# A change to a kernel

A Trainium2 kernel in raw Bass. Each change is traced through the code before it is run; then its result is given, and at the end why.

## The inputs

From the reference program:

~~~python
D_MODEL = 1024
BATCH = 1
SEQ = 512
DEPTH = 2
DEC_BATCH = 8
DEC_SEQ = 1
PAST_LEN = 4096
PAGE_SIZE = 128
DN_HEADS = 4
DN_DK = 128
DN_DV = 128
CONV_W = 4
DN_CHUNK = 64
ATT_HEADS = 8
KV_HEADS = 2
HEAD_DIM = 64
IDX_HEADS = 4
IDX_DIM = 64
TOPK_MAX = 256
ROPE_THETA = 500000.0
ROT_FRACTION = 4
Q_BLOCK = 128
MEM_LEN = 256
MEM_HEADS = 4
MEM_HEAD_DIM = 128
N_KEYS = 128
N_EXPERTS = N_KEYS * N_KEYS
PEER_HEADS = 8
PEER_QDIM = 256
PEER_TOPK = 16
PEER_BLOCK = 128
NORM_EPS = 1e-6
DN_QK_W = DN_HEADS * DN_DK
DN_V_W = DN_HEADS * DN_DV
CONV_DIM = 2 * DN_QK_W + DN_V_W
ATT_Q_W = ATT_HEADS * HEAD_DIM
ATT_KV_W = KV_HEADS * HEAD_DIM
IDX_Q_W = IDX_HEADS * IDX_DIM
MEM_W = MEM_HEADS * MEM_HEAD_DIM
IN_SPLITS = (CONV_DIM, DN_V_W, DN_HEADS, DN_HEADS, ATT_Q_W, ATT_KV_W, ATT_KV_W, IDX_Q_W, IDX_DIM, IDX_HEADS, D_MODEL, D_MODEL)
N_IN = CONV_DIM + DN_V_W + 2 * DN_HEADS + ATT_Q_W + 2 * ATT_KV_W + IDX_Q_W + IDX_DIM + IDX_HEADS + 2 * D_MODEL
F32 = jnp.float32
~~~

The reference program's inputs, by name, type and shape:

~~~text
x_prompt: float32 [1, 512, 1024]
x_sample: float32 [8, 1, 1024]
cache_k: float32 [320, 128, 2, 2, 64]
cache_v: float32 [320, 128, 2, 2, 64]
cache_kidx: float32 [320, 128, 2, 64]
state_conv: float32 [2, 8, 3, 1536]
state_delta: float32 [2, 8, 4, 128, 128]
cache_mem_k: float32 [2, 8, 256, 4, 128]
cache_mem_v: float32 [2, 8, 256, 4, 128]
page_table: int32 [8, 32]
mem_prompt: float32 [1, 256, 1024]
norm_mix: float32 [2, 1024]
w_in: float32 [2, 1024, 5196]
dn_conv_w: float32 [2, 4, 1536]
dn_a_log: float32 [2, 4]
dn_dt_bias: float32 [2, 4]
dn_norm: float32 [2, 128]
w_dn_up: float32 [2, 512, 1024]
w_att_up: float32 [2, 512, 1024]
w_o: float32 [2, 1024, 1024]
norm_mem_q: float32 [2, 1024]
norm_mem_kv: float32 [2, 1024]
w_mq: float32 [2, 1024, 512]
w_mk: float32 [2, 1024, 512]
w_mv: float32 [2, 1024, 512]
w_mo: float32 [2, 512, 1024]
norm_ffn: float32 [2, 1024]
peer_wq: float32 [2, 1024, 2048]
peer_keys: float32 [2, 8, 2, 128, 128]
peer_u: float32 [2, 16384, 1024]
peer_v: float32 [2, 16384, 1024]
norm_final: float32 [1024]
~~~

## The kernel

This version passes the check below. Parts that the changes do not touch are left out, as marked.

~~~python
from contextlib import contextmanager, ExitStack
import numpy as np
# ... lines 3 to 8 stand in the diff
ACT = mybir.ActivationFunctionType
AX = mybir.AxisListType
ds = bass.ds
P = 128
D = 1024
KD = D // P
T = 512
B = 8
DEPTH = 2
TT = T // P
NT = TT + 1
TOK = T + B
TOKP = NT * P
PAST, PAGE = 4096, 128
PAGES = PAST // PAGE
H, DK = 4, 128
CONV = 3 * H * DK
CC = CONV // P
CW = 4
AH, KV, HD = 8, 2, 64
IH, ID = 4, 64
ROT = HD // 4
HALF = ROT // 2
# ... lines 32 to 45 left out
N_IN = C_G + 2 * D
# ... lines 47 to 109 left out
def norm_transposed(g, src, tiles, gains, dst):
    nc = g.nc
    with ExitStack() as ctx:
        gain = ctx.enter_context(g.buffer("gain", [P, 1, KD], FP32))
        sq = ctx.enter_context(g.buffer("sq", [P, D], FP32))
        ss = ctx.enter_context(g.buffer("ss", [P, 4], FP32))
        xn = ctx.enter_context(g.buffer("xn", [P, D], FP32))
        with stage(g, "gain_in") as (block, gain_in):
            @block.sync
            def _(sp):
                sp.dma_start(gain[:], gains, allow_slow_non_contiguous=True).then_inc(gain_in, 16)
                sp.wait_ge(gain_in, 16)
        with nc.Fori(0, tiles) as i:
            with stage(g, "squared", "rooted", "vec", "turned") as (block, squared, rooted, vec, turned):
                x = src[:, ds(i, 1), :].rearrange("p a n -> p (a n)")
                @block.scalar
                def _(act):
                    nc.scalar.activation(sq[:], x, ACT.Square, accum_out=ss[:, 0:1]).then_inc(squared, 1)
                    act.wait_ge(vec, 1)
                    nc.scalar.activation(ss[:, 2:3], ss[:, 1:2], ACT.Sqrt).then_inc(rooted, 1)
                @block.vector
                def _(dve):
                    step = in_order(dve, vec)
                    dve.wait_ge(squared, 1)
                    step(nc.vector.tensor_scalar(ss[:, 1:2], ss[:, 0:1], 1.0 / D, EPS, ALU.mult, ALU.add))
# ... lines 135 to 143 left out
                def _(pe):
                    pe.wait_ge(vec, 3)
                    for k in range(KD):
# ... lines 147 to 149 left out
def linear(g, name, weights, nk, nw, chunks, groups, only=None):
    nc = g.nc
    count = len(groups(0, g.wb[:, 0]))
# ... lines 153 to 159 left out
    with stage(g, name + "_w0", name + "_w1", "v_full", "a_full", "v_free", "a_free") as (
            block, w0, w1, v_full, a_full, v_free, a_free):
        w_in = (w0, w1)
        def wbuf(u):
            return g.wb[:, u].rearrange("p k n -> p (k n)")[:, 0:nk * nw].rearrange("p (k n) -> p k n", k=nk)
        @block.sync
        def _(sp):
            for u in range(2):
                sp.dma_start(wbuf(u), weights(u)).then_inc(w_in[u], 16)
            if chunks > 2:
                with sp.Fori(1, chunks // 2) as it:
                    for u in range(2):
# ... lines 172 to 174 left out
                        else:
                            sp.wait_ge(a_full, (it - 1) * n_a + len(through) - sum(through))
                        sp.dma_start(wbuf(u), weights(it * 2 + u)).then_inc(w_in[u], 16)
        @block.tensor
        def _(pe):
            with pe.Fori(0, chunks // 2) as it:
                at_v = at_a = 0
                for u in range(2):
                    pe.wait_ge(w_in[u], it * 16 + 16)
                    for n, (parts, _) in enumerate(groups(it * 2 + u, wbuf(u))):
# ... lines 185 to 187 left out
                        else:
                            slot, full, free, total, at = 2 + at_a % 2, a_full, a_free, n_a, at_a
                            at_a += 1
                        pe.wait_ge(free, it * total + (at + 1))
                        for side, (lhs, rhs, rows, width) in enumerate(parts):
                            for k in range(nk):
                                last = nc.tensor.matmul(g.ps[0:rows, slot + 4 * side, 0:width], lhs(k), rhs(k),
                                                        start=(k == 0), stop=(k == nk - 1))
                        last.then_inc(full, 1)
        def drain(eng, mine, full, free, total, first, kind):
            eng.sem_inc(free, 2)
            with eng.Fori(0, chunks // 2) as it:
                at = 0
                for u in range(2):
                    for n, (parts, evac) in enumerate(groups(it * 2 + u, wbuf(u))):
                        if to_vector[u * count + n] != mine:
                            continue
                        slot = first + at % 2
# ... lines 206 to 212 left out
            def _(dve):
                drain(dve, True, v_full, v_free, n_v, 0, "vector")
        if n_a:
            @block.scalar
            def _(act):
                drain(act, False, a_full, a_free, n_a, 2, "scalar")
def copy(g, kind, dst, src):
    if kind == "vector":
        return g.nc.vector.tensor_copy(dst, src)
    return g.nc.scalar.copy(dst, src)
# ... lines 223 to 231 left out
def channel_major(g, name, weights, rhs, nk, nw, chunks, evac, only=None, side=True, width=T):
    def groups(j, w):
        out = []
        for m in range(nw // P):
            parts = [(lambda k, m=m: w[:, k, m * P:(m + 1) * P], lambda k: rhs[:, k, 0:width], P, width)]
            if side:
                parts.append((lambda k, m=m: w[:, k, m * P:(m + 1) * P], lambda k: rhs[:, k, T:TOK], P, B))
# ... lines 239 to 241 left out
def convolution(g, l, d, conv):
    nc = g.nc
    S0 = CW - 1 + T
    with ExitStack() as ctx:
# ... lines 246 to 248 left out
        sig = ctx.enter_context(g.buffer("sig", [P, CC, TOK], FP32))
# ... lines 250 to 252 left out
            def _(sp):
                sp.dma_start(past[:], d["state_conv"].rearrange("l b w c -> (l b w) c")
                             [ds(l * (B * (CW - 1)), B * (CW - 1)), :]).then_inc(past_in, 16)
                sp.dma_start(taps[:].rearrange("p w c -> p (w c)"),
                             d["dn_conv_w"].rearrange("l w (c p) -> p l (w c)", p=P)[:, ds(l, 1), :]
                             .rearrange("p l x -> p (l x)"), allow_slow_non_contiguous=True).then_inc(past_in, 16)
            @block.tensor
            def _(pe):
                pe.wait_ge(past_in, 32)
                for c in range(CC):
                    last = nc.tensor.transpose(g.ps[:, 0, c * 24:(c + 1) * 24], past[:, c * P:(c + 1) * P],
                                               g.ident[0:24, 0:24])
                last.then_inc(turned, 1)
            @block.vector
            def _(dve):
                nc.vector.memset(cin[:, :, 0:CW - 1], 0.0)
                dve.wait_ge(turned, 1)
                ps = g.ps[:, 0, 0:CC * 24].rearrange("p (c b w) -> p c b w", c=CC, w=CW - 1)
                for w in range(CW - 1):
                    nc.vector.tensor_copy(win[:, :, :, w], ps[:, :, :, w])
        def evac(kind, c, main, side):
            copy(g, kind, cin[:, ds(c, 1), CW - 1:S0].rearrange("p a n -> p (a n)"), main)
            return copy(g, kind, win[:, ds(c, 1), :, CW - 1].rearrange("p a b -> p (a b)"), side)
        channel_major(g, "conv", weight_rows(d["w_in"], l, 0, KD, 0, 384), g.ht, KD, 384, 4, evac)
        with stage(g, "stored", "vec", "squashed") as (block, stored, vec, squashed):
# ... lines 278 to 289 left out
            def _(dve):
                step = in_order(dve, vec)
                for c in range(CC):
                    def srcs(w):
                        return (cin[:, c, w:w + T], win[:, c, :, w])
                    for part, lo, hi in ((0, 0, T), (1, T, TOK)):
# ... lines 296 to 302 left out
            def _(act):
                for c in range(CC):
                    act.wait_ge(vec, 2 * CW * (c + 1))
                    nc.scalar.activation(sig[:, c, :], conv[:, c, :], ACT.Sigmoid).then_inc(squashed, 1)
def delta_features(g, l, d, conv, kn, vn, gb):
    nc = g.nc
    gg, beta = gb[:, :, 0:H], gb[:, :, H:2 * H]
    with ExitStack() as ctx:
# ... lines 311 to 315 left out
        with stage(g, "squared", "summed", "epsed", "rooted", "vec") as (block, squared, summed, epsed, rooted, vec):
# ... lines 317 to 336 left out
            def _(dve):
                step = in_order(dve, vec)
                for c in range(2 * H):
                    dve.wait_ge(summed, c + 1)
                    nc.vector.tensor_scalar(rt[:, c % 2, 0:T], g.ps[:, c % 2, :], EPS, None, ALU.add)
                    nc.vector.tensor_scalar(rt[:, c % 2, T:TOK], g.ps[:, 2 + c % 2, 0:B], EPS, None,
                                            ALU.add).then_inc(epsed, 1)
# ... lines 344 to 354 left out
            def _(sp):
                for n, v in enumerate((d["dn_a_log"], d["dn_dt_bias"])):
                    sp.dma_start(par[:, n, :], v[ds(l, 1), :].to_broadcast([P, H])).then_inc(par_in, 16)
# ... lines 358 to 395 left out
def delta_prompt(g, l, d, conv, kn, vn, gb, o_all):
    nc = g.nc
    W = H * P
    with ExitStack() as ctx:
        def sb(name, shape=(P, H, P)):
            return ctx.enter_context(g.buffer(name, list(shape), FP32))
        qk = sb("qk", (P, 2 * H, P))
        kc = sb("kc")
        S, gbc, d1, e1, e2, low, lowT, lev, M, MT, Pm, aq, r, vnew, vs, t1 = (
            sb(n) for n in ("S", "gbc", "d1", "e1", "e2", "low", "lowT", "lev", "M", "MT", "Pm", "aq", "r", "vnew", "vs", "t1"))
# ... lines 406 to 417 left out
            def _(dve):
                nc.vector.memset(S[:], 0.0)
        with nc.Fori(0, TT) as c:
# ... lines 421 to 425 left out
            with stage(g, "vec", "grams", "sums", "exps", "level_p", "level_m", "state_read", "solved",
# ... lines 427 to 452 left out
                    step(nc.vector.tensor_tensor(low[:], low[:], mask(g.strict), ALU.mult), "low")
# ... lines 454 to 478 left out
                def _(act):
                    nc.scalar.copy(qk[:], conv[:, 0:2 * H, ds(c * P, P)])
                    nc.scalar.copy(kc[:], kn[:, ds(c, 1), :, :].rearrange("p a h n -> p (a h) n")).then_inc(fetched, 1)
# ... lines 482 to 519 left out
            def _(sp):
                sp.dma_start(d["p_delta"].rearrange("l b h k v -> k (l b) h v")[:, ds(l, 1), :, :]
                             .rearrange("k a h v -> k (a h) v"), S[:]).then_inc(stored, 16)
                sp.wait_ge(stored, 16)
def delta_sample(g, l, d, conv, gb, o_all):
    nc = g.nc
    N = B * H
    with ExitStack() as ctx:
        def sb(name, *shape):
            return ctx.enter_context(g.buffer(name, shape, FP32))
        S = sb("states", P, N, DK)
        ud = sb("u_blocks", N, N, DK)
        rows = sb("rows", N, 2, P)
# ... lines 533 to 560 left out
            def _(act):
                act.wait_ge(ab_in, 16)
                nc.scalar.activation(eg[:], ab[:, :, 0:H], ACT.Exp)
                nc.scalar.copy(bb[:], ab[:, :, H:2 * H])
            @block.vector
            def _(dve):
                nc.vector.memset(o_all[:, TT, :, :], 0.0)
                nc.vector.tensor_copy(kq[:].rearrange("p (b h) x -> p b h x", b=B)[:, :, :, 0], cols(H))
                nc.vector.tensor_copy(kq[:].rearrange("p (b h) x -> p b h x", b=B)[:, :, :, 1], cols(0))
                nc.vector.tensor_copy(bh(vv[:]), cols(2 * H))
# ... lines 571 to 615 left out
            def _(sp):
                sp.wait_ge(vec, 10 + N // 4)
                sp.dma_start(d["s_delta"].rearrange("l b h k v -> k (l b h) v")[:, ds(l * N, N), :], S[:]).then_inc(stored, 16)
                sp.wait_ge(stored, 16)
# ... lines 620 to 631 left out
        def _(act):
            for t in range(tiles):
                act.wait_ge(turned, t + 1)
                nc.scalar.copy(dst[:, :, t * P:(t + 1) * P],
                               g.ps[:, t % 2, :].rearrange("p (k n) -> p k n", k=4)).then_inc(copied, 1)
# ... lines 637 to 640 left out
        def sb(name, *shape):
            return ctx.enter_context(g.buffer(name, shape, FP32))
# ... lines 643 to 645 left out
        of = o_all[:].rearrange("p t h v -> p (t h) v")
# ... lines 647 to 649 left out
            def _(sp):
                sp.dma_start(gain[:], d["dn_norm"][ds(l, 1), :].to_broadcast([P, DK])).then_inc(gain_in, 16)
# ... lines 652 to 666 left out
            def _(act):
                act.wait_ge(vec, 3)
                nc.scalar.activation(ss[:, 2, :], ss[:, 1, :], ACT.Sqrt).then_inc(act_done, 1)
                nc.scalar.activation(sq[:], g.nat[:, :, 0:H * DK], ACT.Sigmoid).then_inc(act_done, 1)
# ... lines 671 to 703 left out
def sparse_prompt(g, l, d, oat):
    nc = g.nc
    with ExitStack() as ctx:
        def sb(name, *shape):
            return ctx.enter_context(g.buffer(name, shape, FP32))
# ... lines 709 to 713 left out
            def _(pe):
                for n, c0 in enumerate((N_K, N_K + HD, N_KI)):
                    for t in range(TT):
                        last = nc.tensor.transpose(g.ps[0:HD, n, t * P:(t + 1) * P], g.nat[:, t, c0:c0 + HD], g.ident)
                    last.then_inc(turned, 1)
            @block.vector
            def _(dve):
                for n, dst in enumerate((kT[:, 0, :], kT[:, 1, :], kiT[:])):
                    dve.wait_ge(turned, n + 1)
                    nc.vector.tensor_copy(dst, g.ps[0:HD, n, :])
        with ExitStack() as inner:
# ... lines 725 to 741 left out
            with nc.Fori(0, TT) as qt:
                with stage(g, "fetched", "turned", "back", "scored", "relued", "vec", "multiplied", "shifted", "exped",
# ... lines 744 to 747 left out
                    def _(act):
# ... lines 749 to 756 left out
                        nc.scalar.copy(qiT[:].rearrange("p h n -> p (h n)"), g.ps[0:ID, 2, :]).then_inc(back, 1)
# ... lines 758 to 768 left out
                    def _(pe):
# ... lines 770 to 776 left out
                        pe.wait_ge(back, 1)
# ... lines 778 to 839 left out
def softmax_rows(g, rows, width, s, small, sem_names=("vec", "exped")):
    nc = g.nc
    with stage(g, *sem_names) as (block, vec, exped):
        @block.vector
        def _(dve):
            step = in_order(dve, vec)
            step(nc.vector.tensor_reduce(small[0:rows, 0:1], s[:], AX.X, ALU.max, negate=True))
            dve.wait_ge(exped, 1)
            step(nc.vector.reciprocal(small[0:rows, 2:3], small[0:rows, 1:2]))
            nc.vector.tensor_scalar(s[:], s[:], small[0:rows, 2:3], None, ALU.mult)
        @block.scalar
        def _(act):
            act.wait_ge(vec, 1)
            nc.scalar.activation(s[:], s[:], ACT.Exp, bias=small[0:rows, 0:1],
                                 accum_out=small[0:rows, 1:2]).then_inc(exped, 1)
def sparse_sample(g, l, d, oat):
    nc = g.nc
    GRP = 4
    NG = PAGES // GRP
    HALVES = TOPK_S // P
    KEYS = PAST + 8
    with ExitStack() as ctx:
        def sb(name, *shape, dt=FP32):
            return ctx.enter_context(g.buffer(name, shape, dt))
        qb = sb("qb", P, B * (B + 1) * AH)
        score = sb("score", B, KEYS)
        rows = sb("addresses", P, HALVES, B, dt=I32)
# ... lines 867 to 872 left out
        with ExitStack() as inner:
# ... lines 874 to 885 left out
                def _(sp):
                    sp.dma_start(g.scratch_w, g.nat[0:B, TT, N_WI:N_WI + IH]).then_inc(w_out, 16)
                    sp.dma_start(g.scratch_kv, g.nat[0:B, TT, N_K:N_K + 2 * KV * HD]).then_inc(w_out, 16)
                    sp.wait_ge(w_out, 32)
                    sp.dma_start(wcol[:], g.scratch_w.rearrange("b (h a) -> (b h) a", a=1)).then_inc(w_in, 16)
# ... lines 891 to 922 left out
            with stage(g, "ki_in0", "ki_in1", "turned", "back", "dotted", "relued", "weighed", "kept") as (
# ... lines 924 to 944 left out
                def _(pe):
                    with pe.Fori(0, NG // 2) as it:
                        for u in range(2):
                            pe.wait_ge(ki_in[u], it * (16 * B * GRP) + 16 * B * GRP)
                            def dots(b):
                                pe.wait_ge(back, it * (2 * B) + (u * B + b + 1))
# ... lines 951 to 968 left out
                def _(act):
                    with act.Fori(0, NG // 2) as it:
                        for n in range(2 * B):
                            act.wait_ge(turned, it * (2 * B) + (n + 1))
                            nc.scalar.copy(kiT[:, n % 2].rearrange("p a s -> p (a s)"),
                                           g.ps[:, n % 2, 0:GRP * P // 2]).then_inc(back, 1)
                @block.vector
                def _(dve):
                    with dve.Fori(0, NG // 2) as it:
                        for u in range(2):
# ... lines 979 to 986 left out
                            nc.vector.tensor_scalar(score[:, ds((it * 2 + u) * (GRP * P), GRP * P)], g.ps[0:B, 2 + u, :],
                                                    0.0, None, ALU.add).then_inc(kept, 1)
# ... lines 989 to 1027 left out
                def _(sp):
                    sp.dma_start(pti[:], d["page_table"].rearrange("(a b) n -> a (b n)", a=1).to_broadcast([P, B * PAGES])
                                 ).then_inc(table_in, 16)
                @block.tensor
                def _(pe):
                    for x in range(HALVES):
                        last = nc.tensor.transpose(g.ps[:, 0, x * B:(x + 1) * B], pos[:, x * P:(x + 1) * P], g.ident[0:B, 0:B])
                    last.then_inc(turned, 1)
# ... lines 1036 to 1056 left out
        with ExitStack() as inner:
# ... lines 1058 to 1068 left out
            with stage(g, "new_in", "vec") as (block, new_in, vec):
                @block.gpsimd
                def _(pool):
                    for x in range(HALVES):
                        for b in range(B):
                            for dst, src in ((ks, d["cache_k"]), (vs, d["cache_v"])):
                                nc.gpsimd.indirect_dma_start(
                                    dst[:, b, x, :], None, src.rearrange("n s l k e -> (n s l) (k e)"),
                                    bass.IndirectOffsetOnAxis(rows[:, x, b:b + 1], 0)).then_inc(g.gathered, 16)
                @block.sync
                def _(sp):
                    sp.dma_start(new[:].rearrange("p b a e -> p (b a e)"),
                                 g.scratch_kv.rearrange("(a b) x -> a (b x)", a=1).to_broadcast([P, B * 2 * KV * HD])
                                 ).then_inc(new_in, 16)
# ... lines 1083 to 1095 left out
            with stage(g, "turned", "back", "multiplied") as (block, turned, back, multiplied):
                @block.tensor
                def _(pe):
                    def dots(n):
                        pe.wait_ge(back, n + 1)
# ... lines 1101 to 1114 left out
                def _(act):
                    for n in range(B // 2):
                        act.wait_ge(turned, n + 1)
                        nc.scalar.copy(ksT[:, n % 2, :], g.ps[:, n % 2, :]).then_inc(back, 1)
# ... lines 1119 to 1121 left out
            with stage(g, "turned", "back", "out_ready") as (block, turned, back, out_ready):
                @block.tensor
                def _(pe):
# ... lines 1125 to 1128 left out
                    pe.wait_ge(back, 1)
# ... lines 1130 to 1139 left out
                def _(dve):
                    dve.wait_ge(turned, 1)
                    nc.vector.tensor_copy(pT[:].rearrange("p x n -> p (x n)"), g.ps[:, 0, 0:HALVES * B * AH]).then_inc(back, 1)
# ... lines 1143 to 1155 left out
        for w, src, first in ((d["w_dn_up"], ot, 0), (d["w_att_up"], oat, KD)):
# ... lines 1157 to 1163 left out
            def _(dve):
                nc.vector.memset(g.ht[:, :, TOK:TOKP], 0.0)
                nc.vector.tensor_tensor(g.ht[:, :, 0:TOK], gate[:, 0:KD, :], gate[:, KD:2 * KD, :], ALU.add)
    token_major(g, "w_o", weight_rows(d["w_o"], l, 0, KD, 0, 512), g.ht, KD, 512, 2,
                lambda kind, t, j, ps: add_to_x(g, t, j, ps), only="vector")
def add_to_x(g, t, j, ps, w=512):
    x = g.x[:, t, ds(j * w, w)]
    return g.nc.vector.tensor_tensor(x, x, ps, ALU.add)
def memory(g, l, d):
    nc = g.nc
    N = B * MH
    with ExitStack() as ctx:
        def sb(name, *shape, dt=FP32):
            return ctx.enter_context(g.buffer(name, shape, dt))
# ... lines 1178 to 1184 left out
                def _(sp):
                    sp.dma_start(mem[:], d["mem_prompt"][0].rearrange("(t p) n -> p t n", p=P)).then_inc(mem_in, 16)
                    sp.wait_ge(mem_in, 16)
# ... lines 1188 to 1193 left out
                def _(sp):
                    for out, src in ((d["p_mem_k"], mk), (d["p_mem_v"], mv)):
                        sp.dma_start(out.rearrange("l b (t p) h e -> p (l b) t (h e)", p=P)[:, ds(l, 1), :, :]
                                     .rearrange("p a t n -> p (a t) n"), src[:]).then_inc(stored, 16)
                    sp.wait_ge(stored, 32)
# ... lines 1199 to 1209 left out
            def _(pe):
                for h in range(MH):
                    for t in range(MT_):
                        last = nc.tensor.transpose(g.ps[:, h, t * P:(t + 1) * P], mk[:, t, h * MD:(h + 1) * MD], g.ident)
                last.then_inc(turned, 1)
            @block.scalar
            def _(act):
                act.wait_ge(turned, 1)
                nc.scalar.copy(mkT[:], g.ps[:, 0:MH, 0:MEM])
        with ExitStack() as inner:
# ... lines 1220 to 1225 left out
            with stage(g, "multiplied", "maxed", "exped", "turned", "back", "ready", "rows_out", "inverted",
# ... lines 1227 to 1230 left out
                def _(pe):
# ... lines 1232 to 1237 left out
                    for i in range(NI):
# ... lines 1239 to 1241 left out
                        if i >= 2:
                            pe.wait_ge(back, i - 1)
# ... lines 1244 to 1246 left out
                        pe.wait_ge(back, i + 1)
# ... lines 1248 to 1271 left out
                def _(act):
                    for i in range(NI):
# ... lines 1274 to 1281 left out
                        nc.scalar.copy(pT[:, i % 2, :, :].rearrange("p k n -> p (k n)"), g.ps[:, 2 + i % 2, 0:MEM]).then_inc(back, 1)
# ... lines 1283 to 1286 left out
def memory_sample(g, l, d, qT, omT):
    nc = g.nc
    N = B * MH
    with ExitStack() as ctx:
        def sb(name, *shape, dt=FP32):
            return ctx.enter_context(g.buffer(name, shape, dt))
# ... lines 1293 to 1300 left out
        with stage(g, "vec") as (block, vec):
            @block.vector
            def _(dve):
                step = in_order(dve, vec)
                step(nc.vector.memset(qz[:], 0.0))
                step(nc.vector.tensor_copy(
                    qz[:].rearrange("p (b h x) -> p b h x", b=B, h=MH)[:, :, :, 0],
                    qT[:, :, T:TOK].rearrange("p h b -> p b h")))
                nc.vector.memset(omT[:, :, TOK:TOKP], 0.0)
        with stage(g, "k_in0", "k_in1", "turned", "back", "multiplied") as (block, k_in0, k_in1, turned, back, multiplied):
            k_in = (k_in0, k_in1)
            @block.sync
            def _(sp):
                for b in range(B):
                    if b >= 2:
                        sp.wait_ge(turned, (b - 1) * MT_)
                    sp.dma_start(kin[:, b % 2], tk[:, ds(l * B + b, 1), :, :].rearrange("p a t n -> p (a t) n")
                                 ).then_inc(k_in[b % 2], 16)
            @block.tensor
            def _(pe):
                def dots(b):
                    pe.wait_ge(back, (b + 1) * MT_)
# ... lines 1323 to 1338 left out
            def _(act):
                for b in range(B):
                    for t in range(MT_):
                        act.wait_ge(turned, b * MT_ + t + 1)
                        nc.scalar.copy(kT[:, b % 2, :, t * P:(t + 1) * P],
                                       g.ps[:, 2 * (b % 2) + t, :].rearrange("p (h m) -> p h m", h=MH)).then_inc(back, 1)
# ... lines 1345 to 1347 left out
        with stage(g, "k_in0", "k_in1", "turned", "back", "ready") as (block, k_in0, k_in1, turned, back, ready):
            k_in = (k_in0, k_in1)
            @block.sync
            def _(sp):
                for b in range(B):
                    if b >= 2:
                        sp.wait_ge(ready, b - 1)
                    sp.dma_start(kin[:, b % 2], tv[:, ds(l * B + b, 1), :, :].rearrange("p a t n -> p (a t) n")
                                 ).then_inc(k_in[b % 2], 16)
            @block.tensor
            def _(pe):
# ... lines 1359 to 1361 left out
                pe.wait_ge(back, 1)
# ... lines 1363 to 1371 left out
            def _(dve):
                dve.wait_ge(turned, 1)
                nc.vector.tensor_copy(pT[:].rearrange("p t n -> p (t n)"), g.ps[:, 0, 0:MT_ * N]).then_inc(back, 1)
                dve.wait_ge(ready, B)
                nc.vector.tensor_copy(omT[:, :, T:TOK], g.ps[:, 1, 0:N].rearrange("p (b h) -> p h b", b=B))
def peer_route(g, l, d, rT):
# ... lines 1378 to 1380 left out
    with ExitStack() as ctx:
        def sb(name, *shape, dt=FP32):
            return ctx.enter_context(g.buffer(name, shape, dt))
        qT = sb("pqT", P, HC, TOKP)
        keysT = sb("keysT", P, HC, NK)
        def evac(kind, m, main, side):
            copy(g, kind, qT[:, ds(m, 1), 0:T].rearrange("p a n -> p (a n)"), main)
            return copy(g, kind, qT[:, ds(m, 1), T:TOK].rearrange("p a n -> p (a n)"), side)
        channel_major(g, "pq", weight_rows(d["peer_wq"], l, 0, KD, 0, 512), g.ht, KD, 512, 4, evac)
        q = sb("pq", P, HC, P)
        s = sb("ps", P, HC, NK)
# ... lines 1392 to 1400 left out
        with stage(g, "keys_in", "turned", "back") as (block, keys_in, turned, back):
            @block.sync
            def _(sp):
                for x in range(0, HC, 8):
                    sp.dma_start(s[:, x:x + 8, :], d["peer_keys"].rearrange("l h c k e -> k (l h c) e")
                                 [:, ds(l * HC + x, 8), :]).then_inc(keys_in, 16)
            @block.tensor
            def _(pe):
                pe.wait_ge(keys_in, 16 * HC // 8)
                for x in range(HC):
                    last = nc.tensor.transpose(g.ps[:, x // 4, (x % 4) * P:(x % 4 + 1) * P], s[:, x, :], g.ident)
                    if x % 4 == 3:
                        last.then_inc(turned, 1)
            @block.scalar
            def _(act):
                for b in range(HC // 4):
                    act.wait_ge(turned, b + 1)
                    nc.scalar.copy(keysT[:, 4 * b:4 * b + 4, :].rearrange("p x k -> p (x k)"), g.ps[:, b, :])
            @block.vector
            def _(dve):
                nc.vector.memset(qT[:, :, TOK:TOKP], 0.0)
        with nc.Fori(0, NT) as t:
            with stage(g, "fetched", "scored", "back", "vec", "exped", "turned") as (
                    block, fetched, scored, back, vec, exped, turned):
                V = {}
                @block.vector
                def _(dve):
# ... lines 1428 to 1440 left out
                    for x in range(HC):
                        if x % 4 == 0:
                            dve.wait_ge(back, x // 4 + 1)
# ... lines 1444 to 1446 left out
                    step(nc.vector.tensor_tensor(
                        cand[:].rearrange("p h (a b) -> p h a b", a=PTOP),
                        halves[:, :, 0, :].unsqueeze(3).to_broadcast([P, PH, PTOP, PTOP]),
                        halves[:, :, 1, :].unsqueeze(2).to_broadcast([P, PH, PTOP, PTOP]), ALU.add))
# ... lines 1451 to 1454 left out
                    step(nc.vector.tensor_tensor(best[:], best[:], small[:, 0, :].unsqueeze(2).to_broadcast([P, PH, PTOP]),
                                                 ALU.subtract), "shifted")
# ... lines 1457 to 1461 left out
                    for c in range(2):
# ... lines 1463 to 1468 left out
                        step(nc.vector.tensor_reduce(route[:, c, :], cand[:].rearrange("p h (k a) -> p (h k) a", a=PTOP),
                                                     AX.X, ALU.add))
                    dve.wait_ge(exped, 1)
                    step(nc.vector.tensor_reduce(small[:, 0, :], best[:], AX.X, ALU.add))
# ... lines 1473 to 1476 left out
                def _(act):
                    nc.scalar.copy(q[:], qT[:, :, ds(t * P, P)]).then_inc(fetched, 1)
                    for b in range(HC // 4):
                        act.wait_ge(scored, b + 1)
                        nc.scalar.copy(s[:, 4 * b:4 * b + 4, :].rearrange("p x k -> p (x k)"), g.ps[:, b, :]).then_inc(back, 1)
# ... lines 1482 to 1484 left out
                    nc.scalar.copy(rT[:, :, ds(t * P, P)], g.ps[:, 4, 0:3 * P].rearrange("p (a n) -> p a n", a=3))
# ... lines 1486 to 1498 left out
NB = TOK // GB
QUADS = GB // 4
def peer_gates(g, rT):
    nc = g.nc
    with ExitStack() as ctx:
        out = ctx.enter_context(g.buffer("gates", [P, 2, NK, GB], FP32))
        hot = ctx.enter_context(g.buffer("hot2", [P, 2, 4, 2, NK], FP32))
        with stage(g, "hot_ready", "multiplied", "emptied", "stored0", "stored1") as (
# ... lines 1507 to 1509 left out
            def _(dve):
                dve.sem_inc(multiplied, 2)
# ... lines 1512 to 1522 left out
            def _(pe):
                pe.sem_inc(emptied, 2)
                for blk in range(NB):
                    with pe.Fori(0, QUADS // 2) as it:
                        for u in range(2):
                            pe.wait_ge(hot_ready, it * 2 + (blk * QUADS + u + 1))
                            pe.wait_ge(emptied, it * 2 + (blk * QUADS + u + 1))
                            for x in range(4):
                                last = nc.tensor.matmul(g.ps[:, u, x * P:(x + 1) * P], hot[:, u, x, 1, :], hot[:, u, x, 0, :],
                                                        start=True, stop=True)
                            last.then_inc(multiplied, 1)
            @block.scalar
            def _(act):
                for blk in range(NB):
                    if blk >= 2:
                        act.wait_ge(stored[blk % 2], 16 * (blk // 2))
                    with act.Fori(0, QUADS // 2) as it:
                        for u in range(2):
                            act.wait_ge(multiplied, it * 2 + (blk * QUADS + u + 3))
                            nc.scalar.copy(out[:, blk % 2, :, ds(it * 8 + 4 * u, 4)],
                                           g.ps[:, u, :].rearrange("p (x k) -> p k x", x=4)).then_inc(emptied, 1)
            @block.sync
            def _(sp):
                for blk in range(NB):
                    sp.wait_ge(emptied, (blk + 1) * QUADS + 2)
                    sp.dma_start(g.gates[:, :, blk * GB:(blk + 1) * GB], out[:, blk % 2]).then_inc(stored[blk % 2], 16)
                sp.wait_ge(stored0, 16 * ((NB + 1) // 2))
# ... lines 1550 to 1578 stand in the diff
                with eng.Fori(1, NG // 2) as it:
                    emit(it)
            @block.sync
            def _(sp):
# ... lines 1583 to 1597 stand in the diff
                return 4 + (w * NCB + c) % 4
            @block.tensor
            def _(pe):
                pe.sem_inc(out_free, 4)
                def outputs(it, w, part):
# ... lines 1603 to 1673 stand in the diff
    norm_transposed(g, g.x, NT, d["norm_ffn"].rearrange("l (k p) -> p l k", p=P)[:, ds(l, 1), :], g.ht)
    with ExitStack() as ctx:
        rT = ctx.enter_context(g.buffer("routeT", [P, 3, TOKP], FP32))
        peer_route(g, l, d, rT)
        peer_gates(g, rT)
    peer_experts(g, l, d)
def layer(g, l, d):
    nc = g.nc
    mixer(g, l, d)
    memory(g, l, d)
    peer(g, l, d)
    with stage(g, "counted") as (block, counted):
        @block.vector
        def _(dve):
            nc.vector.tensor_scalar(g.layer[:], g.layer[:], 1.0, None, ALU.add)
def final(g, d):
    nc = g.nc
    with ExitStack() as ctx:
        gain = ctx.enter_context(g.buffer("fgain", [P, D], FP32))
        y = ctx.enter_context(g.buffer("y", [P, NT, D], FP32))
        ss = ctx.enter_context(g.buffer("fss", [P, 4, NT], FP32))
        with stage(g, "gain_in", "squared", "vec", "rooted", "stored") as (block, gain_in, squared, vec, rooted, stored):
            @block.sync
            def _(sp):
                sp.dma_start(gain[:], d["norm_final"].rearrange("(a n) -> a n", a=1).to_broadcast([P, D])).then_inc(gain_in, 16)
# ... lines 1699 to 1703 left out
            def _(act):
                for t in range(NT):
                    nc.scalar.activation(y[:, t, :], g.x[:, t, :], ACT.Square, accum_out=ss[:, 0, t:t + 1]).then_inc(squared, 1)
                act.wait_ge(vec, 1)
                nc.scalar.activation(ss[:, 2, :], ss[:, 1, :], ACT.Sqrt).then_inc(rooted, 1)
            @block.vector
            def _(dve):
                step = in_order(dve, vec)
                dve.wait_ge(squared, NT)
                step(nc.vector.tensor_scalar(ss[:, 1, :], ss[:, 0, :], 1.0 / D, EPS, ALU.mult, ALU.add))
# ... lines 1714 to 1719 left out
def mixer(g, l, d):
    nc = g.nc
    norm_transposed(g, g.x, NT, d["norm_mix"].rearrange("l (k p) -> p l k", p=P)[:, ds(l, 1), :], g.ht)
    with ExitStack() as ctx:
        def sb(name, shape, dt=FP32):
            return ctx.enter_context(g.buffer(name, shape, dt))
# ... lines 1726 to 1728 left out
        token_major(g, "nat", weight_rows(d["w_in"], l, 0, KD, C_Z, wn), g.ht, KD, wn, 4,
                    lambda kind, t, j, ps: copy(g, kind, g.nat[:, t, ds(j * wn, wn)], ps))
        with ExitStack() as inner:
            def sbi(name, shape, dt=FP32):
                return inner.enter_context(g.buffer(name, shape, dt))
            conv = sbi("conv", [P, CC, TOK])
# ... lines 1735 to 1741 left out
        ot = sb("ot", [P, H, TOKP])
        delta_output(g, l, d, o_all, ot)
        rotary(g, l, d)
        oat = sb("oat", [P, 4, TOKP])
# ... lines 1746 to 1748 left out
def program(nc, d, where):
    with ExitStack() as ctx:
        g = Core(nc)
        def sb(name, shape, dt=FP32):
            return ctx.enter_context(g.buffer(name, shape, dt))
# ... lines 1754 to 1766 left out
        g.x = sb("x", [P, NT, D])
        g.ht = sb("ht", [P, KD, TOKP])
        g.wb = sb("wb", [P, 2, KD, 512])
# ... lines 1770 to 1772 left out
        g.gates = nc.dram_tensor("gates", [P, NK, TOK], FP32, kind="Internal").ap()
        g.gathered = ctx.enter_context(nc.semaphore("gathered"))
        g.ps = ctx.enter_context(nc.psum_tensor("ps", [P, 8, 512], FP32))
# ... lines 1776 to 1785 left out
            def _(dve):
                nc.vector.memset(g.layer[:], 0.0)
                nc.vector.memset(g.x[:, TT, :], 0.0).then_inc(cleared, 1)
# ... lines 1789 to 1795 left out
_OUTS = [('y_prompt', (1, T, D)), ('y_sample', (B, 1, D)),
# ... lines 1797 to 1815 left out
~~~

## The check

Each version is built for the chip and then run in the instruction-level simulator with its race detector on. The run must end, and the outputs must be finite and agree with the reference within bounds. A version can fail by a data race, a semaphore race, a deadlock, NaN or inf, wrong values, a read of memory that it has not written, or a refusal by the build. The simulator fills memory that was never written with NaN and refuses most reads of bytes that still belong to an earlier tile.

## Change 1, to the kernel above

~~~diff
--- before.py
+++ after.py
@@ -3,6 +3,7 @@
 import concourse.bass as bass
 from concourse import mybir
 FP32 = mybir.dt.float32
+FP32R = mybir.dt.float32r
 I32 = mybir.dt.int32
 U32 = mybir.dt.uint32
 ALU = mybir.AluOpType
@@ -1550,29 +1551,45 @@
                 sp.wait_ge(stored1, 16 * (NB // 2))
 def peer_experts(g, l, d):
     nc = g.nc
-    GT = 4
+    GT = 2
     NG = NK // GT
     HALF_TOK = TOK // 2
     COMBOS = [(t, n) for t in range(NT) for n in range(2)]
-    PART = [COMBOS[0:3], COMBOS[3:6], COMBOS[6:8], COMBOS[8:10]]
+    PART = [COMBOS[0:5], COMBOS[5:10]]
     NCB = len(COMBOS)
     uview = d["peer_u"].rearrange("l (i p) n -> p (l i) n", p=P)
     vview = d["peer_v"].rearrange("l (i p) n -> p (l i) n", p=P)
     with ExitStack() as ctx:
         def sb(name, *shape, dt=FP32):
             return ctx.enter_context(g.buffer(name, shape, dt))
-        ub = g.wb[:].rearrange("p a k n -> p a (k n)").rearrange("p a (i n) -> p a i n", i=GT)
-        vb = sb("vb", P, 2, GT, D)
+        flat = g.wb[:].rearrange("p a k n -> p (a k n)")
+        raw = flat.rearrange("p (w a i n) -> p w a i n", w=2, a=2, i=GT)
+        ub, vb = raw[:, 0], raw[:, 1]
+        ht = [sb(f"ht{x}", P, KD, TOK, dt=FP32R) for x in "hl"]
+        v2 = [sb(f"v{x}", P, 2, GT, D, dt=FP32R) for x in "hl"]
+        u2 = [sb(f"u{x}", P, KD, P, dt=FP32R) for x in "hl"]
+        z2 = [sb(f"z{x}", P, 2, GT, TOKP, dt=FP32R) for x in "hl"]
         gt = sb("gt", P, 2, GT, TOK)
-        uT = sb("uT", P, KD, P)
         act_out = sb("act_out", P, 2, TOK)
-        z = sb("z", P, 2, GT, TOK)
-        def rows_of(t):
-            return P if t < TT else B
-        with stage(g, "u_in0", "u_in1", "v_in0", "v_in1", "g_in0", "g_in1", "turned", "back", "a_full", "gelued",
-                   "z_ready", "out_full", "out_free") as (
-                       block, u_in0, u_in1, v_in0, v_in1, g_in0, g_in1, turned, back, a_full, gelued,
-                       z_ready, out_full, out_free):
+        TERMS = ((0, 0), (0, 1), (1, 0))
+        def value(x):
+            return x.bitcast(FP32)
+        with stage(g, "high", "vec") as (block, high, vec):
+            @block.scalar
+            def _(act):
+                for k in range(KD):
+                    nc.scalar.copy(ht[0][:, k, :], g.ht[:, k, 0:TOK]).then_inc(high, 1)
+            @block.vector
+            def _(dve):
+                for k in range(KD):
+                    dve.wait_ge(high, k + 1)
+                    nc.vector.tensor_tensor(ht[1][:, k, :], g.ht[:, k, 0:TOK], value(ht[0][:, k, :]), ALU.subtract)
+                for x in range(2):
+                    nc.vector.memset(z2[x][:, :, :, TOK:TOKP], 0.0)
+        with stage(g, "u_in0", "u_in1", "v_in0", "v_in1", "g_in0", "g_in1", "turned", "a_full", "out_full",
+                   "u_high", "v_high", "gelued", "z_high", "u_low", "v_low", "gated", "z_low", "out_free") as (
+                       block, u_in0, u_in1, v_in0, v_in1, g_in0, g_in1, turned, a_full, out_full,
+                       u_high, v_high, gelued, z_high, u_low, v_low, gated, z_low, out_free):
             u_in, v_in, g_in = (u_in0, u_in1), (v_in0, v_in1), (g_in0, g_in1)
             def pairs(eng, emit):
                 emit(0)
@@ -1583,15 +1600,15 @@
                 def emit(it):
                     for u in range(2):
                         G = it * 2 + u
-                        first = isinstance(it, int)
-                        if not first:
-                            sp.wait_ge(turned, (it - 1) * (2 * GT) + (u + 1) * GT)
+                        before = None if isinstance(it, int) else (it - 1) * (2 * GT) + (u + 1) * GT
+                        if before is not None:
+                            sp.wait_ge(turned, before)
                         sp.dma_start(ub[:, u], uview[:, ds(l * NK + G * GT, GT), :]).then_inc(u_in[u], 16)
-                        if not first:
-                            sp.wait_ge(z_ready, (it - 1) * (2 * GT) + ((u + 1) * GT + 2))
+                        if before is not None:
+                            sp.wait_ge(gated, before)
                         sp.dma_start(gt[:, u], g.gates[:, ds(G * GT, GT), :]).then_inc(g_in[u], 16)
-                        if not first:
-                            sp.wait_ge(out_full, (it - 1) * (2 * NCB) + (u + 1) * NCB)
+                        if before is not None:
+                            sp.wait_ge(v_low, before)
                         sp.dma_start(vb[:, u], vview[:, ds(l * NK + G * GT, GT), :]).then_inc(v_in[u], 16)
                 pairs(sp, emit)
             def combo_bank(w, c):
@@ -1603,71 +1620,94 @@
                     for t, n in part:
                         c = COMBOS.index((t, n))
                         pe.wait_ge(out_free, it * (2 * NCB) + (w * NCB + c + 1))
-                        for i in range(GT):
-                            last = nc.tensor.matmul(g.ps[0:rows_of(t), combo_bank(w, c), :],
-                                                    z[:, w, i, t * P:t * P + rows_of(t)], vb[:, w, i, n * 512:(n + 1) * 512],
-                                                    start=(i == 0), stop=(i == GT - 1))
+                        for m, (i, (x, y)) in enumerate((i, xy) for i in range(GT) for xy in TERMS):
+                            last = nc.tensor.matmul(g.ps[:, combo_bank(w, c), :], z2[x][:, w, i, t * P:(t + 1) * P],
+                                                    v2[y][:, w, i, n * 512:(n + 1) * 512],
+                                                    start=(m == 0), stop=(m == 3 * GT - 1))
                         last.then_inc(out_full, 1)
                 def emit(it):
                     first = isinstance(it, int)
                     for u in range(2):
                         for i in range(GT):
+                            very_first = first and u == 0 and i == 0
+                            done = it * (2 * GT) + (u * GT + i)
                             if i == 0:
                                 pe.wait_ge(u_in[u], it * 16 + 16)
-                            if not (first and u == 0 and i == 0):
-                                pe.wait_ge(back, it * (2 * GT) + (u * GT + i))
+                            if not very_first:
+                                pe.wait_ge(u_low, done)
                             for k in range(KD):
                                 last = nc.tensor.transpose(g.ps[:, k // 4, (k % 4) * P:(k % 4 + 1) * P],
                                                            ub[:, u, i, k * P:(k + 1) * P], g.ident)
                             last.then_inc(turned, 1)
                             if not (first and u == 0):
-                                prev = it if u == 1 else it - 1
                                 if i == 0:
-                                    pe.wait_ge(z_ready, it * (2 * GT) + (u * GT + 2))
-                                    pe.wait_ge(v_in[1 - u], prev * 16 + 16)
-                                outputs(prev, 1 - u, PART[i])
-                            pe.wait_ge(back, it * (2 * GT) + (u * GT + i + 1))
+                                    pe.wait_ge(z_low, it * (2 * GT) + (u * GT + 2))
+                                    pe.wait_ge(v_low, it * (2 * GT) + u * GT)
+                                outputs(it if u == 1 else it - 1, 1 - u, PART[i])
+                            if not very_first:
+                                pe.wait_ge(gelued, done)
+                            pe.wait_ge(u_low, done + 1)
                             for hf in range(2):
-                                for k in range(KD):
-                                    last = nc.tensor.matmul(g.ps[:, 2 + hf, 0:HALF_TOK], uT[:, k, :],
-                                                            g.ht[:, k, hf * HALF_TOK:(hf + 1) * HALF_TOK],
-                                                            start=(k == 0), stop=(k == KD - 1))
+                                for m, (k, (x, y)) in enumerate((k, xy) for k in range(KD) for xy in TERMS):
+                                    last = nc.tensor.matmul(g.ps[:, 2 + hf, 0:HALF_TOK], u2[x][:, k, :],
+                                                            ht[y][:, k, hf * HALF_TOK:(hf + 1) * HALF_TOK],
+                                                            start=(m == 0), stop=(m == 3 * KD - 1))
                             last.then_inc(a_full, 1)
                 pairs(pe, emit)
-                pe.wait_ge(z_ready, NG * GT + 2)
-                pe.wait_ge(v_in[1], 16 * (NG // 2))
+                pe.wait_ge(z_low, NG * GT + 2)
+                pe.wait_ge(v_low, NG * GT)
                 outputs(NG // 2 - 1, 1, COMBOS)
+            turned_tile = g.ps[:, 0:2, :].rearrange("p a n -> p (a n)")
             @block.scalar
             def _(act):
                 with act.Fori(0, NG // 2) as it:
                     for n in range(2 * GT):
-                        act.wait_ge(turned, it * (2 * GT) + (n + 1))
-                        nc.scalar.copy(uT[:].rearrange("p k e -> p (k e)"), g.ps[:, 0:2, :].rearrange("p a n -> p (a n)")
-                                       ).then_inc(back, 1)
-                        act.wait_ge(a_full, it * (2 * GT) + (n + 1))
-                        act.wait_ge(z_ready, it * (2 * GT) + (n + 1))
+                        u, i = n // GT, n % GT
+                        this = it * (2 * GT) + (n + 1)
+                        act.wait_ge(turned, this)
+                        nc.scalar.copy(u2[0][:].rearrange("p k e -> p (k e)"), turned_tile).then_inc(u_high, 1)
+                        if i == 0:
+                            act.wait_ge(v_in[u], it * 16 + 16)
+                        nc.scalar.copy(v2[0][:, u, i, :], vb[:, u, i, :]).then_inc(v_high, 1)
+                        act.wait_ge(a_full, this)
+                        act.wait_ge(z_low, this)
                         nc.scalar.activation(act_out[:, n % 2, :].rearrange("p (a t) -> p a t", a=2),
                                              g.ps[:, 2:4, 0:HALF_TOK], ACT.Gelu).then_inc(gelued, 1)
-            @block.vector
-            def _(dve):
-                dve.sem_inc(z_ready, 2)
+                        act.wait_ge(gated, this)
+                        nc.scalar.copy(z2[0][:, u, i, 0:TOK], act_out[:, n % 2, :]).then_inc(z_high, 1)
+            @block.vector
+            def _(dve):
+                dve.sem_inc(z_low, 2)
                 def outputs(it, w, part):
                     for t, n in part:
                         c = COMBOS.index((t, n))
+                        rows = P if t < TT else B
                         dve.wait_ge(out_full, it * (2 * NCB) + (w * NCB + c + 1))
-                        x = g.x[0:rows_of(t), t, n * 512:(n + 1) * 512]
-                        nc.vector.tensor_tensor(x, x, g.ps[0:rows_of(t), combo_bank(w, c), :], ALU.add).then_inc(out_free, 1)
+                        x = g.x[0:rows, t, n * 512:(n + 1) * 512]
+                        nc.vector.tensor_tensor(x, x, g.ps[0:rows, combo_bank(w, c), :], ALU.add).then_inc(out_free, 1)
                 def emit(it):
                     first = isinstance(it, int)
                     for u in range(2):
                         for i in range(GT):
+                            n = u * GT + i
+                            this = it * (2 * GT) + (n + 1)
+                            dve.wait_ge(u_high, this)
+                            nc.vector.tensor_tensor(u2[1][:].rearrange("p k e -> p (k e)"), turned_tile,
+                                                    value(u2[0][:].rearrange("p k e -> p (k e)")),
+                                                    ALU.subtract).then_inc(u_low, 1)
+                            dve.wait_ge(v_high, this)
+                            nc.vector.tensor_tensor(v2[1][:, u, i, :], vb[:, u, i, :], value(v2[0][:, u, i, :]),
+                                                    ALU.subtract).then_inc(v_low, 1)
                             if not (first and u == 0):
                                 outputs(it if u == 1 else it - 1, 1 - u, PART[i])
                             if i == 0:
                                 dve.wait_ge(g_in[u], it * 16 + 16)
-                            dve.wait_ge(gelued, it * (2 * GT) + (u * GT + i + 1))
-                            nc.vector.tensor_tensor(z[:, u, i, :], act_out[:, i % 2, :], gt[:, u, i, :],
-                                                    ALU.mult).then_inc(z_ready, 1)
+                            dve.wait_ge(gelued, this)
+                            a = act_out[:, n % 2, :]
+                            nc.vector.tensor_tensor(a, a, gt[:, u, i, :], ALU.mult).then_inc(gated, 1)
+                            dve.wait_ge(z_high, this)
+                            nc.vector.tensor_tensor(z2[1][:, u, i, 0:TOK], a, value(z2[0][:, u, i, 0:TOK]),
+                                                    ALU.subtract).then_inc(z_low, 1)
                 pairs(dve, emit)
                 outputs(NG // 2 - 1, 1, COMBOS)
 def peer(g, l, d):
~~~

### Trace

1. The diff, hunk by hunk.
 - Header: adds `FP32R = mybir.dt.float32r`.
 - `peer_experts` setup: `GT` 4→2, so `NG` 32→64; `PART` becomes two lists of five; `ub` and `vb` are both views of `g.wb`; new FP32R buffers `ht`, `v2`, `u2`, `z2` (high and low); `uT`, `z`, the old `vb` go.
 - New stage `high`/`vec` fills `ht` and the tail of `z2`.
 - Main stage: new semaphores `u_high, v_high, u_low, v_low, gated, z_high, z_low`; `back` and `z_ready` go.
 - SP: waits `turned`, `gated`, `v_low`.
 - PE: three-term matmuls, banks 0-1 (transposes), 2-3 (gate input), 4-7 (outputs).
 - ACT: makes the highs and Gelu. DVE: makes the lows, the gating and the output adds.

2. Space per partition. `g.wb` is 2·8·512·4 = 32768 B. The view `(w a i n)` needs 2·2·2·1024 = 8192 elements, equal to 2·8·512. New: `ht` 2·8·520·4 = 33280; `v2` 2·2·2·1024·4 = 32768; `u2` 2·8·128·4 = 8192; `z2` 2·2·2·640·4 = 20480; `gt` 2·2·520·4 = 8320; `act_out` 4160. Sum 107200 B. Old: `vb` 32768, `gt` 16640, `uT` 4096, `act_out` 4160, `z` 16640, sum 74304. Persistent buffers: `x` 5·1024·4 = 20480, `ht` 8·640·4 = 20480, `wb` 32768, sum 73728. Total 180928 B plus persistent items in left-out lines (identity, masks, `g.nat` if program-wide). `g.nat` is used only in the mixer; line 1726-1728 precede `token_major(g, "nat"...)`, so its place looks local to `mixer`, but that is unseen. Against about 208 KiB = 212992 B there remain about 32064 B. The total cannot be formed fully; no refusal follows.

3. Name clash: `sb("ht"+x)` gives `hth`, `htl`, and the others `vh`, `vl`, `uh`, `ul`, `zh`, `zl`. The printed persistent SBUF names are `x`, `ht`, `wb`; no printed clash.

4. Are the FP32R operands legal? Every matmul now has both sides FP32R: `z2`×`v2`, `u2`×`ht`. Each is written by ACT copy or DVE subtract with an FP32R output, so the writer rounds to the type. The tail of `z2` is written by `nc.vector.memset(z2[x][:, :, :, TOK:TOKP], 0.0)`, zero in FP32R. The transposes still take `ub` and `g.ident` in FP32. The rule about FP32R producers is not stated by the Trainium skill; every producer on the page writes the declared type. `bitcast(FP32)` reads the 4-byte word as is.
 Matmul widths: 512 and 260 columns, both even and within one bank (512 fp32); rows full 128. The pattern `ht[y][:, k, 0:260]` is unit step.

5. Setup stage. ACT increments `high` 8 times; DVE waits `k + 1` before subtracting. `g.ht[:, k, 0:TOK]` was written by `norm_transposed`. `vec` is never used there; unused semaphores are harmless. Is the next stage ordered after this one? The same `stage` construction carries DVE and ACT writes to later stages elsewhere, e.g. `nc.vector.memset(cin...)` with no increment before later stages, and `copy(... keysT ...)`; the end of a block must close them.

6. Does reusing `g.wb` for `vb` collide? `peer_route`'s `channel_major` ended earlier; the next `linear` is in a later layer's stage. `ub` is `raw[:, 0]`, `vb` is `raw[:, 1]`: disjoint halves.

7. SP, first trip `it=0`: no waits for u=0,1. For `it=1`, u=0: `before` = 0+2 = 2; `turned`≥2 means both transposes of group 0 are done, so `ub[:,0]` may be refilled. `gated`≥2: `gt[:,0]` was read. `v_low`≥2: `vb[:,0]` read by DVE, which itself waited `v_high`, so the ACT read is ordered too. u=1: 4 each. Middle `it=5`, u=1: 16+4 = 20, the count after group 9. Agrees. DMA increments on `u_in[u]` never have two in flight: the refill needs `turned`, whose PE waited the full `it*16+16`. For `g_in[u]`, `gated` follows DVE's wait. For `v_in`, `v_low` follows ACT's wait. Can SP deadlock by its order u, g, v? Group 0's refill waits only on group 0 events; group 2 needs them all anyway.

8. `vb` is read by DVE with `dve.wait_ge(v_high, this)`, which transits ACT's `v_in` wait at i==0. For i=1 the ACT order follows the earlier wait.

9. PE, first trip. u=0,i=0: wait `u_in0`≥16, transposes into banks 0-1, `turned`=1. Then `u_low`≥1, matmuls into banks 2-3, `a_full`=1. u=0,i=1: `done`=1, `u_low`≥1 (already): banks 0-1 were read by ACT (`u_high`) and DVE (`u_low`); ACT's read came before, since DVE waits `u_high`. Both finished. Then transposes, `turned`=2, `gelued`≥1, `u_low`≥2. Matmul writes banks 2-3 after Gelu 0 read them. Is bank sharing between ACT and DVE concurrent? DVE waits `u_high` first, and ACT next touches banks 0-1 after the next `turned`. Gelu reads banks 2-3 only; DVE touches 4-7.

10. u=1,i=0: `done`=2; transposes, `turned`=3; `z_low`≥0+2+2 = 4, i.e. two real increments: z for group 0 complete; `v_low`≥2. `outputs(0, 0, PART[0])`, five combos. Deadlock check on `z_low`: DVE's second increment for n=1 needs `gelued`≥2, ACT needs `a_full`≥2, emitted by PE in u=0,i=1. Available. `out_free` starts where? In PE, `pe.sem_inc(out_free, 4)`, then wait c+1: combo 0 of w=0 waits 1, so combos 0-3 go at once; combo 4 waits 5, one DVE add. DVE at n=2 does `u_low` first: needs `u_high`≥3; ACT needs `turned`≥3, already given. ACT then copies v high: `v_in1`≥16. DVE `v_low`, then `outputs(0,0,PART[0])`: five adds. No cycle: PE's combo 4 waits for DVE's add 0, which needs out_full 1.

11. Bank mapping: `4 + (w * NCB + c) % 4`. w=0: c=0..9 → 4,5,6,7,4,5,6,7,4,5; w=1: start (10)%4=2 → 6,7,4,... The next it starts w=0 at 20%4=0. Twenty per it, continuous; `out_free` wait value n+1 with 4 seeded means add n−3 done, same bank. Order of production: w=0 then w=1 each it, sequential. Across i: PART[0] is indices 0-4, PART[1] 5-9, in order.

12. ACT's first trip: n=0: `turned`≥1; writes `u2[0]`. WAR against the previous matmuls reading `u2[0]`: for n=1, ACT waited `a_full`≥1 earlier. DVE write of `u2[1]` for n=1: DVE waits `u_high`≥2, after ACT's `a_full`≥1, and DVE's read of `u2[0]` at n=0 precedes `u_low`, which PE needed before `a_full`. Closed.
 `v2[0][:, u, i]` overwrite at group 2 (it=1,u=0,i=0): read by outputs of group 0, issued at u=1,i=0 and i=1 of it=0. ACT's n=0 of it=1 waits `turned`≥5. PE issues that transpose after outputs(0,0,PART[1]) and the a_full=4 matmuls; ACT also waited `a_full`≥4 at n=3, PE in order, matmuls complete in program order. Closed. Also DVE `v2[1]` waits `v_high`. Closed. DVE reading `v2[0]` earlier precedes.

13. `act.wait_ge(z_low, this)` with seed 2: at n, `z_low`≥n+1 means n−1 real increments done, i.e. z for n−2 done, freeing `act_out[n%2]`. `gated`≥this then the copy to `z2[0]`. ACT reading `act_out` for n and DVE reading it: both reads. ACT reads `z_high` copy before next; fine. `z2[0][:, u, i]` overwritten at group 2: group 0's outputs done as in step 12. `z2[1]` follows `z_high`. DVE in-place product `a`: two ops, second reads `a` written by the first on the same engine; between them `dve.wait_ge(z_high, this)`, and z_high follows `gated`, whose completion is therefore known.

14. Same-engine hazards: DVE `u_low` reads `u2[0]` only. Output adds on `g.x` in the same place occur ten combos apart; DVE waits `out_full`, which chains from PE's `out_free`; for add n+10, PE waited `out_free` n+11, i.e. add n+7 done. Closed. ACT Gelu writes `act_out`, ACT copy reads it after `gated`≥this, which followed `gelued`. Closed.

15. Deadlock at u=0,i=0 of it=1: PE waits `u_low`≥4 (DVE n=3). DVE n=3 produces `u_low` at its start after finishing n=2, needing `z_low` of n=2: ACT Gelu n=2 after `a_full`≥3. PE at n=3 had waited `u_low`≥3, done. PE then needs `gelued`≥4 only after outputs; outputs of group 1 need `z_low`≥4+2 = 6, four real, DVE n=3: requires `gelued`≥4 ← `a_full`≥4, issued. `v_low`≥4: done. Then DVE n=4: `u_high`≥5 ← `turned`≥5 issued. No cycle. Last: `z_low`≥130, 128 real plus 2; `v_low`≥128; outputs of w=1, it=31: `out_free` 31·20+10+c+1; DVE matches with `COMBOS`. `pairs` emits 0, then loop from 1 to 31.

16. Values: TERMS keep high·high, high·low, low·high; the dropped low·low is tiny. In sample tile t=4, columns 8..127 of the `z2` slice are zero, and DVE adds only `rows` = 8. PSUM group start at `m == 0`, stop at 3·GT−1 = 5. Correct. Gate `gt` two-slot width `GT` matches `ds(G*GT, GT)`.

17. Weighing. The riskiest accesses are the overwrites of `v2` and `z2` by ACT two groups later, closed by `act.wait_ge(a_full, this)` after in-order PE outputs, and banks 2-3 closed by `pe.wait_ge(gelued, done)`. The remaining doubts are total space through left-out buffers and FP32R acceptance; no printed line refuses either. The forecast is a pass.

Verdict before the run: it passes the check (chance of passing: 77 in 100).

### Result

The version was refused by the build.

~~~text
AssertionError: memset: ap has dtype dt.float32r, which MEMSET cannot write (the compiler back end fails NEFF generation with NCC_IXCG864, an ISA check); memset a float32 bitcast of the access pattern instead, ap.bitcast(dt.float32), which fills it with the constant's float32 bits (a float32r matmul truncates the low 12 mantissa bits of whatever the tile holds)
  line 1724, in layer: peer(g, l, d)
  line 1719, in peer: peer_experts(g, l, d)
  line 1582, in peer_experts: @block.vector
  line 1588, in _: nc.vector.memset(z2[x][:, :, :, TOK:TOKP], 0.0)
~~~

## Trying a fix

The build refuses `nc.vector.memset(z2[x][:, :, :, TOK:TOKP], 0.0)`: the access pattern has dtype float32r, which MEMSET cannot write. The change set this off by declaring `z2` with `dt=FP32R` and clearing columns `TOK` to `TOKP`, 520 to 640, so that the last token tile can be multiplied with all 128 rows. Step 4 of the trace named this memset and took it for a legal producer, zero in FP32R; that is where it went wrong. The repair has to keep the zeros, because the matmuls of `t` = 4 read all 120 tail columns, and to give MEMSET a float32 view of the same bytes. The helper `value`, defined above the stage, is such a bitcast. Zero has the same bits in both types, so truncation of low mantissa bits loses nothing. The other printed memsets write tiles that are not declared FP32R.

~~~diff
--- before.py
+++ after.py
@@ -1586,5 +1586,5 @@
                     nc.vector.tensor_tensor(ht[1][:, k, :], g.ht[:, k, 0:TOK], value(ht[0][:, k, :]), ALU.subtract)
                 for x in range(2):
-                    nc.vector.memset(z2[x][:, :, :, TOK:TOKP], 0.0)
+                    nc.vector.memset(value(z2[x][:, :, :, TOK:TOKP]), 0.0)
         with stage(g, "u_in0", "u_in1", "v_in0", "v_in1", "g_in0", "g_in1", "turned", "a_full", "out_full",
                    "u_high", "v_high", "gelued", "z_high", "u_low", "v_low", "gated", "z_low", "out_free") as (
~~~

The memset now sees float32 over the same 4-byte words, the form that the message itself asks for, and no count, buffer size or wait changes. The refusal came early in `peer_experts`, so later lines were never built: a check that float32r operands come from rounding producers might object to the float32 zeros, and the three-term main stage may hide a race or another refusal. The traced waits close, so a pass is likelier than not. Chance of passing: 72 in 100.

The patched version passed the check.

The run confirms that the wrapped memset builds and that the rest of change 1, unbuilt until then, passes the check; the patched version was not run on a chip. The patch cures the fault and gives up nothing. "has to keep the zeros" is too strong: the adds read `g.ps[0:rows, ...]`, with 8 rows at `t` = 4, so the tail needs only written, finite values.

## Why change 1 failed

The rule that decides the case comes from the message and concerns the dtype of the memset's operand, so the assertion is raised as the instruction is created, before any semaphore or value matters. Before the change the old `z` was float32, had only `TOK` columns and needed no memset; `rows_of` kept its matmuls to the columns that were written.

On a chip. The build refuses this version, so no program exists and nothing reaches a chip.

The trace in hindsight. Step 4 went wrong. It says "every producer on the page writes the declared type" and so let the memset pass along with the copies and subtracts that have float32r outputs. Memset was not tested as an instruction of its own. The printed code gives a hint: the change already defines `value` for float32 views, yet uses it only where DVE reads a high buffer back, not on this memset's output. Step 17 kept "FP32R acceptance" as a doubt but let it close for want of a line that refuses.

Step 12's claim that the `v2[0]` overwrite is ordered by `turned`≥5 and `a_full`≥4 stands, and the patched version passed with those waits unchanged. The sum of 107200 B in step 2 is correct. Steps 11 and 14 are off by one when adds are counted from zero, as step 10 counts them: with four seeded, a wait of n + 1 means adds up to n − 4 are done, and a wait of n + 11 means adds up to n + 6 are done; both conclusions still hold. Step 14's "reads `u2[0]` only" leaves out `turned_tile`, which the same subtract reads; PE writes that tile, so no same-engine hazard follows.

To carry over. When a change turns a buffer to float32r, check each instruction that writes it by kind: a memset cannot write a float32r access pattern, and a float32 bitcast of the slice cures it, while the copies and subtracts here were accepted as they stood.
